# A change to a kernel

A Trainium2 kernel in Tile for eight cores. Each change is traced through the code before it is run; then its result is given, and at the end why.

## The inputs

From the reference program:

~~~python
D_MODEL = 1024
BATCH = 1
SEQ = 512
DEPTH = 2
HEAD_DIM = 64
CONV_CH = 256
CONV_WIDTH = 3
HGRN_HEADS = 4
HGRN_DK = 64
HGRN_DV = 64
HGRN_QK = HGRN_HEADS * HGRN_DK
HGRN_WIDTH = HGRN_HEADS * HGRN_DV
CHUNK = 64
FOX_HEADS = 8
FOX_WIDTH = FOX_HEADS * HEAD_DIM
Q_BLOCK = 128
MIX_WIDTH = CONV_CH + HGRN_WIDTH + FOX_WIDTH
MIX_IN_SIZES = (CONV_CH, CONV_CH, CONV_CH,
                HGRN_QK, HGRN_QK, HGRN_WIDTH, HGRN_WIDTH,
                FOX_WIDTH, FOX_WIDTH, FOX_WIDTH, FOX_HEADS)
MIX_IN = sum(MIX_IN_SIZES)
D_FF = 2816
EPS = 1e-6
MASK_VALUE = -1e30
kernel_name = "hybrid_parallel_conv_hgrn2_fox_macaron"
_drawn_inputs = setup_float32
def setup_float32(seed: int = 0) -> dict:
    key = jax.random.key(0)
    ks = jax.random.split(key, 17)
    nrm = jax.random.normal
    f32 = jnp.float32
    return {
        "x": nrm(ks[0], (BATCH, SEQ, D_MODEL), f32),
        "ffn1_norm": 1.0 + 0.02 * nrm(ks[1], (DEPTH, D_MODEL), f32),
        "ffn1_w_in": nrm(ks[2], (DEPTH, D_MODEL, 2 * D_FF), f32) * D_MODEL ** -0.5,
        "ffn1_w_out": nrm(ks[3], (DEPTH, D_FF, D_MODEL), f32) * D_FF ** -0.5,
        "mix_norm": 1.0 + 0.02 * nrm(ks[4], (DEPTH, D_MODEL), f32),
        "w_mix_in": nrm(ks[5], (DEPTH, D_MODEL, MIX_IN), f32) * D_MODEL ** -0.5,
        "conv_w": nrm(ks[6], (DEPTH, CONV_WIDTH, CONV_CH), f32) * CONV_WIDTH ** -0.5,
        "hgrn_lb_logits": nrm(ks[7], (DEPTH, HGRN_QK), f32),
        "hgrn_out_gain": 1.0 + 0.02 * nrm(ks[8], (DEPTH, HGRN_DV), f32),
        "fox_q_gain": 1.0 + 0.02 * nrm(ks[9], (DEPTH, HEAD_DIM), f32),
        "fox_k_gain": 1.0 + 0.02 * nrm(ks[10], (DEPTH, HEAD_DIM), f32),
        "fox_f_bias": 2.0 + 0.5 * nrm(ks[11], (DEPTH, FOX_HEADS), f32),
        "w_mix_out": nrm(ks[12], (DEPTH, MIX_WIDTH, D_MODEL), f32) * MIX_WIDTH ** -0.5,
        "ffn2_norm": 1.0 + 0.02 * nrm(ks[13], (DEPTH, D_MODEL), f32),
        "ffn2_w_in": nrm(ks[14], (DEPTH, D_MODEL, 2 * D_FF), f32) * D_MODEL ** -0.5,
        "ffn2_w_out": nrm(ks[15], (DEPTH, D_FF, D_MODEL), f32) * D_FF ** -0.5,
    }
def setup_float32(seed=0):
    import zlib
    import numpy as np
    out = dict(_drawn_inputs(seed))
    spreads = {}
    factors = {'ffn1_norm': 3.086,
     'hgrn_out_gain': 6.995,
     'fox_q_gain': 8.0,
     'fox_k_gain': 8.0,
     'ffn2_norm': 5.439}
    for name, (base, spread) in spreads.items():
        noise = np.random.default_rng([zlib.crc32(name.encode()), seed]).standard_normal(out[name].shape)
        drawn = base * np.exp(spread * noise) if base else spread * noise
        out[name] = __import__('jax').numpy.asarray(drawn.astype(out[name].dtype))
    for name, factor in factors.items():
        out[name] = (out[name] * factor).astype(out[name].dtype)
    return out
def setup_inputs():
    return {k: jnp.asarray(v).astype(jnp.bfloat16) for k, v in setup_float32(0).items()}
~~~

## The kernel

This version passes the check below. Parts that the changes do not touch are left out, as marked.

~~~python
import numpy as np
import ml_dtypes
import concourse.bass as bass
from concourse import mybir
BF = mybir.dt.bfloat16
F16 = mybir.dt.float16
F32 = mybir.dt.float32
U16 = mybir.dt.uint16
U8 = mybir.dt.uint8
AF = mybir.ActivationFunctionType
ALU = mybir.AluOpType
AX = mybir.AxisListType
G8 = [list(range(8))]
A8 = ("core_a", "core_b", "hbm")
EPS = 1e-6
FB = [(0, 128), (128, 128), (256, 96)]
N_PHASES = 6
BIAS = 1e6
LOOK = 0
LOOK_COST = 1e5
RESERVE = 2
WARM = 0.7
BANKS = 7
PASSES = 6
def input_shard_spec():
    return {
        "ffn1_norm": (None, A8),
        "ffn2_norm": (None, A8),
        "mix_norm": (None, A8),
        "ffn1_w_out": (None, A8, None),
        "ffn2_w_out": (None, A8, None),
        "w_mix_in": (None, A8, None),
        "conv_w": (None, None, A8),
        "hgrn_lb_logits": (None, ("core_a", "core_b")),
        "hgrn_out_gain": (None, "hbm"),
        "fox_f_bias": (None, A8),
    }
class Bank:
    def __init__(self, bid, like, steps=()):
        self.bid, self.like, self.steps = bid, like, steps
    def _step(self, f):
        return Bank(self.bid, f(self.like), self.steps + (f,))
    def __getitem__(self, i):
        return self._step(lambda a: a[i])
    def rearrange(self, *a, **k):
        return self._step(lambda x: x.rearrange(*a, **k))
    def bitcast(self, dt):
        return self._step(lambda x: x.bitcast(dt))
    def on(self, bank):
        a = bank
        for f in self.steps:
            a = f(a)
        return a
    ap = property(lambda self: self.like.ap)
    offset = property(lambda self: self.like.offset)
    dtype = property(lambda self: self.like.dtype)
    shape = property(lambda self: self.like.shape)
    space = property(lambda self: self.like.space)
    tensor = property(lambda self: self.like.tensor)
def is_ap(x):
    return type(x).__name__ == "AP" or isinstance(x, Bank)
def nbytes(dt):
    return 4 if dt == F32 else 1 if dt == U8 else 2
def in_psum(ap):
    return "PSUM" in str(ap.space)
def region(ap):
    d = ap.ap
    ps, pn = d[0]
    lo = ap.offset % ps
    hi = lo + sum((n - 1) * s for s, n in d[1:]) + 1
    z = nbytes(ap.dtype)
    p0 = ap.offset // ps
    name = ap.bid if isinstance(ap, Bank) else ap.tensor.name
    return name, p0, p0 + pn, lo * z, hi * z
class Op:
    __slots__ = ("eng", "fn", "cost", "lat", "reads", "writes", "preds", "succs", "level", "half", "kind", "start",
                 "ins", "idx", "hooks", "dma", "group", "banks", "done", "queued", "wait")
ENGINES = {"V": "vector", "S": "scalar", "P": "gpsimd", "T": "tensor"}
class Recorder:
    def __init__(self, graph, eng, real):
        self.graph, self.eng, self.real = graph, eng, real
    def __getattr__(self, method):
        def call(**kw):
            return self.graph.add(self.eng, getattr(self.real, method), method, kw)
        return call
class Graph:
    def __init__(self, tc):
        self.tc, self.ops, self.half, self.phase = tc, [], 0, 0
        self.last = {}
        self.bank = {}
        self.where = {}
    def cost(self, eng, method, kw):
# ... lines 93 to 98 left out
        n = 1
        for _, m in out.ap[1:]:
            n *= m
        if eng == "T":
            if method == "matmul":
                c = 1
                for _, m in kw["rhs"].ap[1:]:
                    c *= m
                return max(c, 40) * (0.5 if kw["rhs"].dtype != F32 else 1.3) + 6, 190
            return 73, 190
        if eng == "S":
            return n * 0.833 + (95 if not in_psum(out) else 60) + (93 if "accum_out" in kw else 0), 200
        if eng == "P":
            if method == "tensor_tensor":
                return (290 + 190 * n if kw.get("op") == ALU.pow else n * 2.3 + 90), 130
            return n * (4.0 if method == "tensor_scalar" else 1.05) + 90, 130
        ins = [v for k, v in kw.items() if is_ap(v) and k not in ("out",)]
        if method == "tensor_tensor_scan":
            return n * 2.08 + 50, 130
        if method == "tensor_reduce":
            m = 1
            for _, x in kw["in_"].ap[1:]:
                m *= x
            return m * 1.04 + 65, 130
        if method == "scalar_tensor_tensor":
            return n * 1.04 + 130, 130
        small = all(nbytes(a.dtype) == 2 and not in_psum(a) for a in ins + [out])
        if method == "tensor_tensor":
            return n * (0.52 if small else 1.04) + 66, 130
        if method in ("tensor_copy", "memset"):
            return n * (0.26 if small else 1.04) + 66, 130
        if method == "tensor_scalar":
            return n * (0.26 if small else 0.8) + 66, 130
        return n * 1.04 + 66, 130
    def add(self, eng, fn, method, kw, reads=None, writes=None, cost=None, kind=None, dma=0, hooks=(), args=()):
        op = Op()
        op.group = 2 * self.phase + self.half
        op.eng, op.half, op.kind, op.dma, op.hooks = eng, self.half, kind, dma, list(hooks)
        held = {v.bid for v in kw.values() if isinstance(v, Bank)}
        op.banks = held
        def issue():
            at = lambda v: v.on(self.physical[self.where[v.bid]]) if isinstance(v, Bank) else v
            return fn(*args, **{k: at(v) for k, v in kw.items()})
        op.fn = issue
        if cost is None:
            op.cost, op.lat = self.cost(eng, method, kw)
        else:
            op.cost, op.lat = cost
        if writes is None:
            writes = [kw[k] for k in ("out", "accum_out") if is_ap(kw.get(k))]
        if reads is None:
            reads = [v for k, v in kw.items() if is_ap(v) and k not in ("out", "accum_out")]
            if method == "copy_predicated":
                reads = reads + writes
        op.idx, op.ins, op.start, op.wait = len(self.ops), None, None, 0.0
        op.preds, op.succs = {}, []
        sbuf = lambda a: str(a.space).split(".")[-1] not in ("DRAM",)
        rd = [region(a) for a in reads if sbuf(a)]
        wr = [region(a) for a in writes if sbuf(a)]
        for name, p0, p1, b0, b1 in rd:
            for o, w, q0, q1, c0, c1 in self.last.get(name, ()):
                if w and q0 < p1 and p0 < q1 and c0 < b1 and b0 < c1:
                    self.edge(o, op, o.lat)
        for name, p0, p1, b0, b1 in wr:
            keep = []
            for e in self.last.get(name, ()):
                o, w, q0, q1, c0, c1 = e
                if q0 < p1 and p0 < q1 and c0 < b1 and b0 < c1:
                    self.edge(o, op, o.lat if w else 60)
                    if p0 <= q0 and q1 <= p1 and b0 <= c0 and c1 <= b1:
                        continue
                keep.append(e)
            self.last[name] = keep
            if eng == "T":
                if name in self.bank:
                    self.edge(self.bank[name], op, 0)
                self.bank[name] = op
        for r in rd:
            self.last.setdefault(r[0], []).append((op, False) + r[1:])
        for r in wr:
            self.last.setdefault(r[0], []).append((op, True) + r[1:])
        for o in op.hooks:
            self.edge(o, op, o.lat)
        self.ops.append(op)
        return op
    def edge(self, a, b, lat):
        if a is b:
            return
        if a.eng == b.eng and a.eng == "T":
            lat = 0
        if a.idx not in b.preds or b.preds[a.idx] < lat:
            b.preds[a.idx] = lat
    def schedule(self):
        ops = self.ops
# ... lines 193 to 199 left out
        for _ in range(PASSES):
# ... lines 201 to 204 left out
        _, t, self.order, self.where, starts = best
# ... lines 206 to 208 left out
    def share_dma(self):
        queues = {}
        for o in sorted((o for o in self.ops if o.dma), key=lambda o: o.start):
            queues.setdefault(o.eng, []).append(o)
        free, ready, late = 0.0, {e: 0.0 for e in queues}, 0.0
        while any(queues.values()):
            e = min((e for e in queues if queues[e]), key=lambda e: max(ready[e], queues[e][0].queued))
            o = queues[e].pop(0)
            free = ready[e] = max(free, o.queued) + o.dma
            late = max(late, abs(free - o.done))
            o.wait = free - o.dma - o.queued
        return late
    def place(self):
        ops = self.ops
        self.where = {}
        need = {o.idx: len(o.preds) for o in ops}
        est = {o.idx: 0.0 for o in ops}
        users, done_at = {}, {}
        for o in ops:
            for b in o.banks:
                users[b] = users.get(b, 0) + 1
        left = {}
        for o in ops:
            left[o.group] = left.get(o.group, 0) + 1
        free_at = [0.0] * BANKS
        where = self.where
# ... lines 235 to 240 left out
        def earliest(o, top):
            t = est[o.idx]
            if any(b not in where for b in o.banks):
                idle = sorted(f for f in free_at if f is not None)
                if len(idle) <= (0 if o.group == top else RESERVE):
                    return None
                t = max(t, idle[0])
            return t
        while len(order) < len(ops):
# ... lines 250 to 264 left out
            avail[e].remove(o)
            left[o.group] -= 1
            for b in o.banks:
                if b not in where:
                    idle = [i for i in range(BANKS) if free_at[i] is not None]
                    i = min(idle, key=lambda i: free_at[i])
                    where[b], free_at[i] = i, None
            o.start = t
            end = t + o.cost
            free[e] = end
            if o.dma:
                o.queued = end + (440 if e == "P" else 1400)
                done = o.done = o.queued + o.wait + o.dma
            else:
                done = end
            for b in o.banks:
                users[b] -= 1
                done_at[b] = max(done_at.get(b, 0.0), end + 150)
                if not users[b]:
                    free_at[where[b]] = done_at[b]
# ... lines 285 to 292 left out
    def keep_warm(self, make):
        out, last = [], 0.0
        for o in self.order:
            if o.eng == "T":
                gap = o.start - last
                if gap > 500:
                    out += [(last + 130 * i, make) for i in range(int(gap * WARM / 134))]
                last = o.start + o.cost
            out.append((o.start, o))
        out.sort(key=lambda e: e[0])
        self.order = [e[1] for e in out]
    def emit(self):
        sync = mybir.DependencyInfo(mybir.DependencyClass.Sync, mybir.DependencyReason.DATA)
        for o in self.order:
            if not isinstance(o, Op):
                o()
                continue
            o.ins = o.fn()
            for h in o.hooks:
                self.tc.add_manual_dep(o.ins.ins, h.ins.ins.name, sync, reason="paces the loads")
class Kern:
    def __init__(self, tc, ins, outs):
        self.tc, self.nc, self.ins, self.out = tc, tc.nc, ins, outs[0]
        self.bufs = {}
    def run(self):
        tc, nc = self.tc, self.nc
        with (
            tc.sbuf_pool(name="sb", bufs=1) as sb,
            tc.psum_pool(name="ps", bufs=1) as ps,
        ):
            self.sb = sb
            self.banks = [ps.tile([128, 512], F32, name=f"bank{i}") for i in range(8)]
            self.g = Graph(tc)
            self.V = Recorder(self.g, "V", nc.vector)
            self.S = Recorder(self.g, "S", nc.scalar)
            self.P = Recorder(self.g, "P", nc.gpsimd)
            self.T = Recorder(self.g, "T", nc.tensor)
            self.n_banks = 0
            self.g.physical = [b[:] for b in self.banks]
            self.n_ex = 0
            self.cc = None
            self.shared = []
            self.pid = nc.sync.partition_id()
            self.g.phase = -2
            self.tables()
            self.setup()
            self.body()
            self.g.schedule()
            self.warm = self.buf("warm", [128, 256], BF)
            self.nc.vector.memset(self.warm[:], 0.0)
            if WARM:
                self.g.keep_warm(
                    lambda: nc.tensor.matmul(
                        out=self.banks[7][:, 0:256], lhsT=self.warm[:, 0:128], rhs=self.warm[:], start=True, stop=True
                    )
                )
            with tc.collective(replica_groups=G8, shared_outs=[s for s in self.shared], sems=self.n_ex) as cc:
                self.cc = cc
                with tc.manual_schedule():
                    self.g.emit()
    def buf(self, name, shape, dt):
        if name not in self.bufs:
            self.bufs[name] = self.sb.tile(list(shape), dt, name=name)
        return self.bufs[name]
    def ps(self, h, shape, dt=F32):
        self.n_banks += 1
        b = Bank(self.n_banks, self.banks[0][:])
        if dt != F32:
            b = b.bitcast(dt)
        n = int(np.prod(shape[1:]))
        b = b[:, 0:n]
        if len(shape) == 3:
            b = b.rearrange("p (a b) -> p a b", a=shape[1])
        return b
    def load(self, out, in_, bytes_, hooks=(), eng="D", run=512):
        t = bytes_ / 334.0 * max(1.0, 512 / run)
        real = self.nc.sync if eng == "D" else self.nc.scalar
        return self.g.add(
            eng if eng == "D" else "S", real.dma_start, "dma_start", dict(out=out, in_=in_), cost=(450, 1000), dma=t,
            hooks=hooks,
        )
    def exchange(self, dst, src, pattern, raw=False, hooks=()):
        i = self.n_ex
        self.n_ex += 1
        d, s = (dst.bitcast(U16), src.bitcast(U16)) if raw else (dst, src)
        kw = {"repeat" if "R p S" not in pattern else "rearrange": pattern}
        def go():
            inc = self.cc.remote_dma_broadcast_einops(d, s, remote_sem=self.cc.sems[i], **kw)
            self.cc.wait_inc(self.cc.sems[i], inc, acquire=[dst])
            return self.cc.triggers[-1]
        n = int(np.prod(dst.shape)) * nbytes(dst.dtype)
        return self.g.add(
            "P", go, "exchange", {}, reads=[src], writes=[dst], cost=(100, 400), dma=n / 360.0, hooks=hooks
        )
    def tables(self):
        self.g.add(
            "S", self.nc.scalar.preload_act_table_set, "table", {}, cost=(1283, 0), args=("natural_log_exp_and_others",)
        )
    def act(self, **kw):
        return self.S.activation(**kw)
    def inline(self, arr, dt, name):
        d = self.nc.inline_tensor(np.ascontiguousarray(arr), name=name)
        t = self.buf("c_" + name, arr.shape, dt)
        self.load(t[:], d[:, :], arr.size * nbytes(dt))
        return t
    def setup(self):
        nc, ins, V, P = self.nc, self.ins, self.V, self.P
        pid, buf = self.pid, self.buf
# ... lines 401 to 418 left out
        self.one32 = buf("one32", [128, 128], F32)
        self.fill(self.one32[:], 1.0)
        self.onebf = buf("onebf", [128, 128], BF)
# ... lines 422 to 425 left out
        self.xs = buf("xs", [128, 512], F32)
    def gain(self, nm, hooks=()):
        t = self.buf("g_" + nm, [128, 2], BF)
        self.load(t[:], self.ins[nm].rearrange("l p -> p l"), 30000, hooks=hooks)
        t32 = self.buf("g32_" + nm, [128, 2], F32)
        self.P.tensor_copy(out=t32[:], in_=t[:])
        self.gains[nm] = t32
    def constants(self, hook):
        buf = self.buf
# ... lines 435 to 457 left out
    def state(self):
        buf = self.buf
# ... lines 460 to 463 left out
        self.scm = [buf(f"scm{i}", [128, 128], BF) for i in range(4)]
        self.lfp = [buf(f"lfp{i}", [128, 66], F32) for i in range(4)]
        self.lfs = [buf(f"lfs{i}", [128, 66], F32) for i in range(2)]
        for i in range(4):
            self.fill(self.scm[i][:], 0.0)
            self.fill(self.lfp[i][:], 0.0)
        for t in self.lfs:
            self.fill(t[:], 0.0)
        self.v16 = buf("v16", [128, 4, 162], F16)
        self.u = buf("u", [64, 514], F16)
        self.fill(self.u[32:64, 0:2], 0.0)
        self.carry = buf("carry", [128, 64], BF)
    def fill(self, ap, v):
        self.g.add("P", self.nc.gpsimd.memset, "memset", dict(), args=(ap, v), writes=[ap], reads=[], cost=(200, 130))
    def ffn_weights(self, l, which, hooks, parts=(0, 1, 2)):
        ins, pid, buf = self.ins, self.pid, self.buf
        wi_d, wo_d = ins[f"ffn{which}_w_in"], ins[f"ffn{which}_w_out"]
        if (l, which) == (1, 2):
            wi = buf("stage", [128, 7448], BF)[:, 0:5632].rearrange("p (s k c) -> p s k c", s=2, k=8)
        else:
            wi = buf(f"wi{which}", [128, 2, 8, 352], BF)[:]
        wo = buf(f"wo{which if which == 1 else (l, which)}", [128, 3, 1024], BF)
        for s in range(2):
            if s in parts:
                self.load(
                    wi[:, s],
                    wi_d[l][:, bass.ds(pid * 352 + (s * 2816), 352)].rearrange("(k p) c -> p k c", p=128),
                    720896, hooks=hooks[s],
                )
        if 2 in parts:
            self.load(wo[:, 0:2, :], wo_d[l][0:256, :].rearrange("(j p) c -> p j c", p=128), 524288, hooks=hooks[2])
            self.load(wo[0:96, 2, :], wo_d[l][256:352, :], 196608, hooks=hooks[2])
        self.W[l, which] = (wi, wo)
    def mix_load(self, l, hooks):
        st = self.buf("stage", [128, 7448], BF)
        ws, pk = st[:, 0:3336], st[:, 3336:7448].rearrange("p (r c) -> p r c", r=8)
        self.load(ws, self.ins["w_mix_in"][l], 853000, hooks=hooks)
        self.W[l, "ws"] = ws, pk
    def mix_weights(self, l, hooks=()):
        ws, pk = self.W[l, "ws"]
        cp = self.P.tensor_copy
# ... lines 505 to 520 left out
        wm = self.buf(f"wm{l}", [128, 8, 514], BF)
# ... lines 522 to 526 left out
        self.W[l, "mix"] = (wm, self.W[l, "wmo"])
    def mix_out_weights(self, l, hooks):
        ins, pid = self.ins, self.pid
        wo = self.buf(f"wmo{l}", [128, 1024], BF)
        wod = ins["w_mix_out"][l]
        self.load(wo[0:64, :], wod[bass.ds(pid * 64 + 512, 64), :], 131072, hooks=hooks)
        self.load(wo[64:96, :], wod[bass.ds(pid * 32, 32), :], 65536, hooks=hooks)
        self.load(wo[96:128, :], wod[bass.ds(pid * 32 + 256, 32), :], 65536, hooks=hooks)
        self.W[l, "wmo"] = wo
    def col(self, src, p0, n, name, cols=1):
        t = self.buf(name + "b", [128, cols], BF)
        self.load(t[p0 : p0 + n, :], src, 30000, hooks=self.hook)
        t32 = self.buf(name, [128, cols], F32)
        self.P.tensor_copy(out=t32[p0 : p0 + n, :], in_=t[p0 : p0 + n, :])
        return t32
    def mix_params(self):
        ins, buf, V = self.ins, self.buf, self.V
        self.qg = self.col(ins["fox_q_gain"].rearrange("l p -> p l"), 0, 64, "qg", 2)
        V.tensor_scalar(out=self.qg[0:64, :], in0=self.qg[0:64, :], scalar1=0.125, scalar2=None, op0=ALU.mult)
        self.kg = self.col(ins["fox_k_gain"].rearrange("l p -> p l"), 64, 64, "kg", 2)
        og = buf("ogb", [128, 2, 32], BF)
        for l in range(2):
            self.load(og[:, l, :], ins["hgrn_out_gain"][l : l + 1, :].to_broadcast([128, 32]), 30000, hooks=self.hook)
        self.og = buf("og", [128, 2, 32], F32)
        self.P.tensor_copy(out=self.og[:], in_=og[:])
        cw = self.col(ins["conv_w"].rearrange("l w p -> p (l w)"), 32, 32, "cw", 6)
        self.dcw = buf("dcw", [64, 6, 32], BF)
        for i in range(6):
            self.P.tensor_scalar(
                out=self.dcw[32:64, i, :], in0=self.id_bf[32:64, 32:64], scalar1=cw[32:64, i : i + 1], scalar2=None,
                op0=ALU.mult,
            )
        fb = buf("fbb", [128, 2], BF)
        self.load(fb[:], ins["fox_f_bias"].rearrange("l o -> o l").to_broadcast([128, 2]), 30000, hooks=self.hook)
        self.fb = buf("fb", [128, 2], F32)
        V.tensor_copy(out=self.fb[:], in_=fb[:])
        for p0 in (0, 64):
            self.lg = self.col(ins["hgrn_lb_logits"].rearrange("l p -> p l"), p0, 64, "lg", 2)
    def lower_bounds(self):
        buf, V = self.buf, self.V
        lg, h = self.lg, slice(0, 128)
        d = buf("lbd", [128, 1], F32)
        V.tensor_tensor(out=d[h], in0=lg[h, 0:1], in1=lg[h, 1:2], op=ALU.subtract)
        self.act(out=d[h], in_=d[h], func=AF.Exp)
        V.tensor_scalar(out=d[h], in0=d[h], scalar1=1.0, scalar2=None, op0=ALU.add)
        self.lb = buf("lb", [128, 2], F32)
        self.fill(self.lb[:], 0.0)
        V.reciprocal(out=self.lb[h, 1:2], in_=d[h])
        self.qsc = buf("qsc", [128, 2], F32)
        self.fill(self.qsc[:], 1.0)
        V.tensor_scalar(out=self.qsc[h, :], in0=self.lb[h, :], scalar1=-1.0, scalar2=1.0, op0=ALU.mult, op1=ALU.add)
    def a2a(self, part, h):
        recv = self.recv[h]
        self.exchange(recv[:], part[:], "R p S f -> S p R f")
        return recv
    def reduce(self, recv, h, on_pe):
        V, T = self.V, self.T
# ... lines 584 to 591 left out
        V.tensor_tensor(out=s4, in0=recv[:, 0:4, :], in1=recv[:, 4:8, :], op=ALU.add)
        s2 = half16(1)[:, 0:512].rearrange("p (a b) -> p a b", a=2)
        V.tensor_tensor(out=s2, in0=s4[:, 0:2, :], in1=s4[:, 2:4, :], op=ALU.add)
        s1 = self.buf(f"s1{h}", [128, 256], F32)
        V.tensor_tensor(out=s1[:], in0=s2[:, 0, :], in1=s2[:, 1, :], op=ALU.add)
        return V.tensor_tensor(out=xs, in0=xs, in1=s1[:], op=ALU.add)
    def gather(self, h, gain, fold, xs=None):
        V, T = self.V, self.T
        xs = self.xs[:, h * 256 : h * 256 + 256] if xs is None else xs
        snd = self.buf(f"snd{h}", [128, 256], F16)
        V.tensor_scalar(out=snd[:], in0=xs, scalar1=gain, scalar2=None, op0=ALU.mult)
        ag = self.ag[h]
        self.exchange(ag[:], snd[:], "R p f -> S p R f", raw=True)
        sq = self.buf(f"sq{h}", [128, 256], BF)
        self.act(out=sq[:], in_=xs, func=AF.Square)
        ps = self.ps(h, [128, 256])
        T.matmul(out=ps[0:1, :], lhsT=self.onebf[:, 0:1], rhs=sq[:], start=True, stop=True)
        row = self.buf(f"row{h}", [1, 256], F32)
        self.sent = V.tensor_copy(out=row[:], in_=ps[0:1, :])
        rows = self.rows[h]
        self.exchange(rows[:], row[:], "R p f -> S (R p) f", raw=True)
        return ag, self.inv(rows, h, fold)
    def inv(self, rows, h, fold):
        T = self.T
        n = 386 if fold else 256
        ps = self.ps(h, [128, 386])
        T.matmul(out=ps[:, 0:256], lhsT=self.one32[0:8, :], rhs=rows[:], start=True, stop=True)
        if fold:
            for b in range(2):
                c = slice(b * 128, b * 128 + 128)
                T.matmul(
                    out=ps[b * 64 : b * 64 + 64, 256:384], lhsT=self.one32[0:8, 0:64], rhs=rows[:, c], start=True,
                    stop=True,
                )
            for b in range(2):
                c = slice(b * 128, b * 128 + 128)
                T.matmul(
                    out=ps[:, 384 + b : 385 + b], lhsT=rows[:, c], rhs=self.one32[0:8, 0:1], start=True, stop=True
                )
        ivb = self.buf(f"ivb{h}", [128, 386], F32)
        self.act(out=ivb[:, 0:n], in_=ps[:, 0:n], func=AF.Ln, scale=1.0 / 1024, bias=self.eps[:])
        self.act(out=ivb[:, 0:n], in_=ivb[:, 0:n], func=AF.Exp, scale=-0.5)
        return ivb[:, 384:386], ivb
    def ffn(self, l, which, h, xg, inv):
        T, V, P, act = self.T, self.V, self.P, self.act
        wi, wo = self.W[l, which]
        iv, ivb = inv
        hT = self.buf(f"hT{h}", [128, 3, 256], F16)
        gus = [self.ps(h, [128, 2, 256]) for _ in range(3)]
        def proj(j, s):
            f0, m = FB[j]
            for k in range(8):
                T.matmul(
                    out=gus[j][:m, s, :], lhsT=wi[:, s, k, f0 : f0 + m], rhs=xg[:, k, 0:256],
                    start=k == 0, stop=k == 7,
                )
        gates = []
        for j, (_, m) in enumerate(FB):
            proj(j, 0)
            t = self.buf(f"T{h}{j}", [128, 256], F32)
            sg = self.buf(f"U{h}{j}", [128, 256], F32)
            V.tensor_tensor(out=t[:m], in0=gus[j][:m, 0, :], in1=ivb[:m, 0:256], op=ALU.mult)
            act(out=sg[:m], in_=t[:m], func=AF.Exp, scale=-1.0)
            act(out=sg[:m], in_=sg[:m], func=AF.Ln, bias=1.0)
            act(out=sg[:m], in_=sg[:m], func=AF.Exp, scale=-1.0)
            P.tensor_tensor(out=t[:m], in0=t[:m], in1=ivb[:m, 0:256], op=ALU.mult)
            V.tensor_tensor(out=sg[:m], in0=sg[:m], in1=t[:m], op=ALU.mult)
            gates.append(sg)
        for j, (_, m) in enumerate(FB):
            proj(j, 1)
            V.tensor_tensor(out=hT[:m, j, :], in0=gates[j][:m], in1=gus[j][:m, 1, :], op=ALU.mult)
        if (l, which) == (1, 2):
            return self.last_out(h, hT, wo)
        part = self.buf(f"part{h}", [128, 8, 256], F16)
        for d2 in range(4):
            o = self.ps(h, [128, 2, 256])
            for d in range(2):
                for j, (f0, m) in enumerate(FB):
                    c = (d2 * 2 + d) * 128
                    T.matmul(out=o[:, d, :], lhsT=wo[:m, j, c : c + 128], rhs=hT[:m, j, :], start=j == 0, stop=j == 2)
            self.evac = act(out=part[:, d2 * 2 : d2 * 2 + 2, :], in_=o, func=AF.Copy, scale=0.5)
        return self.a2a(part, h)
    def last_out(self, h, hT, wo):
        T, V, act = self.T, self.V, self.act
# ... lines 676 to 700 left out
    def mix(self, l, h, xg, inv):
        V, P, T, act = self.V, self.P, self.T, self.act
        ps_, buf = self.ps, self.buf
        wm, wmo = self.W[l, "mix"]
        iv, ivb = inv
        H0 = h * 256
        L, Q = slice(0, 64), slice(96, 128)
        HB = (slice(0, 64), slice(64, 128))
        def tile(shape, dt, name, tag=None):
            return buf(tag or f"{name}{h}", shape, dt)
        pf = ps_(h, [128, 256])
        for k in range(8):
            T.matmul(out=pf, lhsT=wm[:, k, 0:128], rhs=xg[:, k, 0:256], start=k == 0, stop=k == 7)
        A = tile([128, 256], F32, "A")
        V.tensor_tensor(out=A[:], in0=pf, in1=ivb[:, 0:256], op=ALU.mult)
        ph = ps_(h, [128, 2, 128])
        for i in (1, 0):
            for tb in range(2):
                for k in range(8):
                    T.matmul(
                        out=ph[HB[tb], i, :], lhsT=wm[:, k, 128 + 64 * i : 192 + 64 * i],
                        rhs=xg[:, k, tb * 128 : tb * 128 + 128], start=k == 0, stop=k == 7,
                    )
        zz, q = tile([128, 128], F32, "zz"), tile([128, 128], F32, "q")
        V.tensor_tensor(out=zz[:], in0=ph[:, 1, :], in1=ivb[:, 256:384], op=ALU.mult)
        V.scalar_tensor_tensor(
            out=q[:], in0=ph[:, 0, :], scalar=self.qsc[:, l : l + 1], in1=ivb[:, 256:384], op0=ALU.mult, op1=ALU.mult
        )
        z = tile([128, 2], F32, "zf")
        for tb in range(2):
            pt = ps_(h, [128, 162])
            for k in range(8):
                T.matmul(
                    out=pt, lhsT=xg[:, k, tb * 128 : tb * 128 + 128], rhs=wm[:, k, 256:418], start=k == 0, stop=k == 7
                )
            ivc = iv[:, tb : tb + 1]
            V.tensor_scalar(
                out=z[:, tb : tb + 1], in0=pt[:, 128:129], scalar1=ivc, scalar2=self.fb[:, l : l + 1],
# ... lines 739 to 745 left out
        V.tensor_tensor(out=A3[:], in0=pv, in1=ivb[:, 0:256], op=ALU.mult)
        hv = self.v16[:, 2 * h : 2 * h + 2, 64:128]
# ... lines 748 to 776 left out
        eb = tile([128, 128], F32, "eb")
# ... lines 778 to 781 left out
        kw = tile([128, 128], BF, "kw")
        kp = tile([128, 128], BF, "kp")
        qp = tile([128, 128], BF, "qp")
        qt = tile([128, 128], BF, "qt")
        kq = tile([128, 3, 128], BF, "kq")
        V.scalar_tensor_tensor(out=kp[:], in0=ek[:], scalar=1e35, in1=k0[:], op0=ALU.min, op1=ALU.mult)
        V.scalar_tensor_tensor(out=qp[:], in0=ex[:, 0, :], scalar=1e35, in1=q[:], op0=ALU.min, op1=ALU.mult)
# ... lines 789 to 798 left out
        sG = tile([128, 2, 32], F32, "sG")
# ... lines 800 to 802 left out
        V.scalar_tensor_tensor(out=na[:], in0=z[:], scalar=-1.0, in1=z[:], op0=ALU.mult, op1=ALU.min)
# ... lines 804 to 806 left out
        for tb in range(2):
# ... lines 808 to 812 left out
        R = slice(64, 66)
        pc = ps_(h, [128, 256])
        before = []
# ... lines 816 to 818 left out
        for tb in range(2):
# ... lines 820 to 834 left out
        sq = tile([128, 256], BF, "qksq")
        P.tensor_tensor(out=sq[:], in0=A[:], in1=A[:], op=ALU.mult)
        pss = ps_(h, [128, 256])
        T.matmul(out=pss, lhsT=self.onebd[:], rhs=sq[:], start=True, stop=True)
# ... lines 839 to 849 left out
        C = slice(32, 64)
        V.tensor_tensor(out=self.u[C, H0 + 2 : H0 + 258], in0=A3[C], in1=A3[64:96], op=ALU.mult)
        pcv = ps_(h, [128, 256])
        for w in range(3):
            T.matmul(
                out=pcv[64:96, :], lhsT=self.dcw[C, 3 * l + w, :], rhs=self.u[C, H0 + w : H0 + w + 256],
                start=w == 0, stop=w == 2,
            )
        V.tensor_tensor(out=y[64:96, :], in0=pcv[64:96, :], in1=A3[Q], op=ALU.mult)
        nb = 2 * h + 2
        pts = buf(f"pts{h}", [128, nb, 256], F16)
        for qb in range(2):
            nk = (2 * h + qb + 1) * 128
# ... lines 863 to 874 left out
            nkb = nk // 128
            ppt = ps_(h, [128, 4, 128])
            for j in range(nkb):
                T.matmul(out=ppt[:, j, :], lhsT=p16[:, j * 128 : j * 128 + 128], rhs=dg[:], start=True, stop=True)
            act(out=pts[:, 0:nkb, qb * 128 : qb * 128 + 128], in_=ppt[:, 0:nkb, :], func=AF.Copy)
        oss = tile([128, 2], F32, "oss")
        junk = tile([128, 64], F32, "ojunk")
        ohs = [ps_(h, [128, 64]) for _ in range(2)]
        for tb in range(2):
            hb, oh = HB[tb], ohs[tb]
            scm = self.scm[2 * h + tb]
            psc = ps_(h, [128, 128])
            T.matmul(out=psc, lhsT=kp[hb], rhs=qp[hb], start=True, stop=True)
            for i, m in enumerate((16, 32, 64)):
                for c in range(0, 128, 2 * m):
                    T.matmul(
                        out=psc[c : c + m, c + m : c + 2 * m], lhsT=kq[hb, i, c : c + m],
                        rhs=kq[hb, i, c + m : c + 2 * m], start=True, stop=True,
                    )
            V.copy_predicated(out=scm[:], mask=self.bmask, data=psc)
            first, last = h == 0 and tb == 0, h == 1 and tb == 1
            T.matmul(out=oh, lhsT=scm[:], rhs=hv[:, tb, :], start=True, stop=first)
            if not first:
                T.matmul(out=oh, lhsT=qt[hb], rhs=self.carry[hb, :], start=False, stop=True)
            if not last:
                pkt = ps_(h, [128, 64], BF)
                T.transpose(out=pkt, in_=kw[hb], identity=self.id_bf[hb, hb])
                kwt = buf(f"kwt{h}{tb}", [128, 64], BF)
                act(out=kwt[:], in_=pkt, func=AF.Copy)
                pu = ps_(h, [128, 64])
                T.matmul(out=pu[hb], lhsT=kwt[:], rhs=hv[:, tb, :], start=True, stop=True)
                nxt = self.carry[HB[1 - tb], :]
                if first:
                    V.tensor_copy(out=nxt, in_=pu[hb])
                else:
                    V.scalar_tensor_tensor(
                        out=nxt, in0=self.carry[hb, :], scalar=eb[hb, 127:128], in1=pu[hb], op0=ALU.mult, op1=ALU.add
                    )
            act(out=junk[:], in_=oh, func=AF.Square, accum_out=oss[:, tb : tb + 1])
        act(out=oss[:], in_=oss[:], func=AF.Ln, scale=1.0 / 64, bias=self.eps[:])
        act(out=oss[:], in_=oss[:], func=AF.Exp, scale=-0.5)
        yt = tile([128, 2, 32], F16, "yt")
        pyt = ps_(h, [128, 256], F16)
        for tb in range(2):
            V.scalar_tensor_tensor(
                out=yt[:, tb, :], in0=ohs[tb][:, 32:64], scalar=oss[:, tb : tb + 1], in1=sG[:, tb, :],
                op0=ALU.mult, op1=ALU.mult,
            )
            T.transpose(out=pyt[Q, tb * 128 : tb * 128 + 128], in_=yt[:, tb, :], identity=self.id16)
        V.tensor_copy(out=y[Q, :], in_=pyt[Q, :])
        pov = ps_(h, [128, 256])
        for j in range(nb):
            c0 = 128 if j == nb - 1 else 0
            T.matmul(
                out=pov[L, c0:256], lhsT=self.v16[:, j, 0:64], rhs=pts[:, j, c0:256],
                start=j == 0, stop=j == nb - 1,
            )
        act(out=y[L, :], in_=pov[L, :], func=AF.Copy)
        part = buf(f"part{h}", [128, 8, 256], F16)
        for d2 in range(4):
            o = ps_(h, [128, 2, 256])
            for d in range(2):
                c = (d2 * 2 + d) * 128
# ... lines 938 to 943 left out
    def prologue(self, h):
        own = self.ps(h, [128, 256], BF)
        for b in range(2):
            self.T.transpose(
                out=own[:, b * 128 : b * 128 + 128], in_=self.xown[:, 2 * h + b, :], identity=self.id_bf[:]
            )
        res = self.gather(h, self.gains["ffn1_norm"][:, 0:1], False, own)
        self.V.tensor_copy(out=self.xs[:, h * 256 : h * 256 + 256], in_=own)
        return res
    def body(self):
        buf = self.buf
        self.recv = [buf(f"recv{h}", [128, 8, 256], F16) for h in range(2)]
        self.ag = [buf(f"ag{h}", [128, 8, 256], F16) for h in range(2)]
        self.rows = [buf(f"rows{h}", [8, 256], F32) for h in range(2)]
        self.shared += [t[:] for t in self.recv + self.ag + self.rows]
        self.last = []
        for q in range(4):
            half = lambda t: t[:, 0:8, (q % 2) * 128 : (q % 2) * 128 + 128]
            part = buf(f"lp{q}", [128, 8, 128], F16)
            recv = buf(f"lr{q}", [128, 8, 128], F16)
            fa = buf(f"fa{q}", [128, 8, 128], BF)
            self.shared += [recv[:], fa[:]]
# ... lines 966 to 972 left out
        self.g.half = 0
        self.ffn_weights(0, 1, [[]] + [hook] * 2)
        self.g.phase = 0
        self.g.half = 1
# ... lines 977 to 982 left out
        for i, (l, w) in enumerate(phases):
# ... lines 984 to 1008 left out
            for h in range(2):
# ... lines 1010 to 1014 left out
                if i == 2 and h == 0:
                    self.ffn_weights(1, 1, [None, None, [self.sent]], [2])
def kernel(tc, ins, outs):
    Kern(tc, ins, outs).run()
~~~

## The check

Each version is built for the chip and then run in the instruction-level simulator with its race detector on. The run must end, and the outputs must be finite and agree with the reference within bounds. A version can fail by a data race, a semaphore race, a deadlock, NaN or inf, wrong values, a read of memory that it has not written, or a refusal by the build. The simulator fills memory that was never written with NaN and refuses most reads of bytes that still belong to an earlier tile. Tile gives a tile its slot at its first write; tiles of one tag take their slots in the order in which the code first writes them, while other ready work may be reordered; a deadlock over slots is found when the kernel is built.

## Change 1, to the kernel above

~~~diff
--- before.py
+++ after.py
@@ -22,6 +22,7 @@
 WARM = 0.7
 BANKS = 7
 PASSES = 6
+SWITCH = 109
 def input_shard_spec():
     return {
         "ffn1_norm": (None, A8),
@@ -74,7 +75,7 @@
     return name, p0, p0 + pn, lo * z, hi * z
 class Op:
     __slots__ = ("eng", "fn", "cost", "lat", "reads", "writes", "preds", "succs", "level", "half", "kind", "start",
-                 "ins", "idx", "hooks", "dma", "group", "banks", "done", "queued", "wait")
+                 "ins", "idx", "hooks", "dma", "group", "banks", "done", "queued", "wait", "mode")
 ENGINES = {"V": "vector", "S": "scalar", "P": "gpsimd", "T": "tensor"}
 class Recorder:
     def __init__(self, graph, eng, real):
@@ -104,10 +105,10 @@
                 c = 1
                 for _, m in kw["rhs"].ap[1:]:
                     c *= m
-                return max(c, 40) * (0.5 if kw["rhs"].dtype != F32 else 1.3) + 6, 190
+                return max(c, 40) * (0.5 if kw["rhs"].dtype != F32 else 1.03) + 6, 190
             return 73, 190
         if eng == "S":
-            return n * 0.833 + (95 if not in_psum(out) else 60) + (93 if "accum_out" in kw else 0), 200
+            return n * 0.833 + (51 if in_psum(kw["in_"]) else 95) + 91 * (is_ap(kw.get("bias")) or is_ap(kw.get("scale"))), 200
         if eng == "P":
             if method == "tensor_tensor":
                 return (290 + 190 * n if kw.get("op") == ALU.pow else n * 2.3 + 90), 130
@@ -121,7 +122,7 @@
                 m *= x
             return m * 1.04 + 65, 130
         if method == "scalar_tensor_tensor":
-            return n * 1.04 + 130, 130
+            return n * 1.04 + (130 if is_ap(kw["scalar"]) else 70), 130
         small = all(nbytes(a.dtype) == 2 and not in_psum(a) for a in ins + [out])
         if method == "tensor_tensor":
             return n * (0.52 if small else 1.04) + 66, 130
@@ -151,6 +152,7 @@
             if method == "copy_predicated":
                 reads = reads + writes
         op.idx, op.ins, op.start, op.wait = len(self.ops), None, None, 0.0
+        op.mode = self.mode(method, kw) if eng == "T" else None
         op.preds, op.succs = {}, []
         sbuf = lambda a: str(a.space).split(".")[-1] not in ("DRAM",)
         rd = [region(a) for a in reads if sbuf(a)]
@@ -181,6 +183,11 @@
             self.edge(o, op, o.lat)
         self.ops.append(op)
         return op
+    def mode(self, method, kw):
+        a = kw["lhsT"] if method == "matmul" else kw["in_"]
+        k, m = a.ap[0][1], int(np.prod([n for _, n in a.ap[1:]]))
+        size = lambda n: 32 if n <= 32 else 64 if n <= 64 else 128
+        return size(k), size(m)
     def edge(self, a, b, lat):
         if a is b:
             return
@@ -224,6 +231,7 @@
         need = {o.idx: len(o.preds) for o in ops}
         est = {o.idx: 0.0 for o in ops}
         users, done_at = {}, {}
+        mode = None
         for o in ops:
             for b in o.banks:
                 users[b] = users.get(b, 0) + 1
@@ -271,6 +279,10 @@
                     where[b], free_at[i] = i, None
             o.start = t
             end = t + o.cost
+            if e == "T":
+                if o.mode != mode:
+                    end += SWITCH
+                mode = o.mode
             free[e] = end
             if o.dma:
                 o.queued = end + (440 if e == "P" else 1400)
@@ -470,9 +482,14 @@
         for t in self.lfs:
             self.fill(t[:], 0.0)
         self.v16 = buf("v16", [128, 4, 162], F16)
-        self.u = buf("u", [64, 514], F16)
-        self.fill(self.u[32:64, 0:2], 0.0)
-        self.carry = buf("carry", [128, 64], BF)
+        self.u = buf("u", [128, 514], F16)
+        self.fill(self.u[:], 0.0)
+        self.carry = [buf(f"carry{i}", [128, 64], BF) for i in range(2)]
+        self.yt = [buf(f"yt{h}", [128, 2, 128], F16) for h in range(2)]
+        for t in self.carry + self.yt:
+            self.fill(t[:], 0.0)
+        self.dcw = buf("dcw", [128, 6, 128], BF)
+        self.fill(self.dcw[:], 0.0)
     def fill(self, ap, v):
         self.g.add("P", self.nc.gpsimd.memset, "memset", dict(), args=(ap, v), writes=[ap], reads=[], cost=(200, 130))
     def ffn_weights(self, l, which, hooks, parts=(0, 1, 2)):
@@ -550,10 +567,9 @@
         self.og = buf("og", [128, 2, 32], F32)
         self.P.tensor_copy(out=self.og[:], in_=og[:])
         cw = self.col(ins["conv_w"].rearrange("l w p -> p (l w)"), 32, 32, "cw", 6)
-        self.dcw = buf("dcw", [64, 6, 32], BF)
         for i in range(6):
             self.P.tensor_scalar(
-                out=self.dcw[32:64, i, :], in0=self.id_bf[32:64, 32:64], scalar1=cw[32:64, i : i + 1], scalar2=None,
+                out=self.dcw[32:64, i, 64:96], in0=self.id_bf[32:64, 32:64], scalar1=cw[32:64, i : i + 1], scalar2=None,
                 op0=ALU.mult,
             )
         fb = buf("fbb", [128, 2], BF)
@@ -605,33 +621,25 @@
         sq = self.buf(f"sq{h}", [128, 256], BF)
         self.act(out=sq[:], in_=xs, func=AF.Square)
         ps = self.ps(h, [128, 256])
-        T.matmul(out=ps[0:1, :], lhsT=self.onebf[:, 0:1], rhs=sq[:], start=True, stop=True)
+        T.matmul(out=ps, lhsT=self.onebf[:], rhs=sq[:], start=True, stop=True)
         row = self.buf(f"row{h}", [1, 256], F32)
         self.sent = V.tensor_copy(out=row[:], in_=ps[0:1, :])
         rows = self.rows[h]
-        self.exchange(rows[:], row[:], "R p f -> S (R p) f", raw=True)
+        self.exchange(rows[0:8, :], row[:], "R p f -> S (R p) f", raw=True)
         return ag, self.inv(rows, h, fold)
     def inv(self, rows, h, fold):
         T = self.T
-        n = 386 if fold else 256
-        ps = self.ps(h, [128, 386])
-        T.matmul(out=ps[:, 0:256], lhsT=self.one32[0:8, :], rhs=rows[:], start=True, stop=True)
+        n = 258 if fold else 256
+        ps = self.ps(h, [128, 258])
+        T.matmul(out=ps[:, 0:256], lhsT=self.one32[:], rhs=rows[:], start=True, stop=True)
         if fold:
             for b in range(2):
                 c = slice(b * 128, b * 128 + 128)
-                T.matmul(
-                    out=ps[b * 64 : b * 64 + 64, 256:384], lhsT=self.one32[0:8, 0:64], rhs=rows[:, c], start=True,
-                    stop=True,
-                )
-            for b in range(2):
-                c = slice(b * 128, b * 128 + 128)
-                T.matmul(
-                    out=ps[:, 384 + b : 385 + b], lhsT=rows[:, c], rhs=self.one32[0:8, 0:1], start=True, stop=True
-                )
-        ivb = self.buf(f"ivb{h}", [128, 386], F32)
+                T.matmul(out=ps[:, 256 + b : 257 + b], lhsT=rows[:, c], rhs=self.one32[:, 0:1], start=True, stop=True)
+        ivb = self.buf(f"ivb{h}", [128, 258], F32)
         self.act(out=ivb[:, 0:n], in_=ps[:, 0:n], func=AF.Ln, scale=1.0 / 1024, bias=self.eps[:])
         self.act(out=ivb[:, 0:n], in_=ivb[:, 0:n], func=AF.Exp, scale=-0.5)
-        return ivb[:, 384:386], ivb
+        return ivb[:, 256:258], ivb
     def ffn(self, l, which, h, xg, inv):
         T, V, P, act = self.T, self.V, self.P, self.act
         wi, wo = self.W[l, which]
@@ -713,19 +721,19 @@
             T.matmul(out=pf, lhsT=wm[:, k, 0:128], rhs=xg[:, k, 0:256], start=k == 0, stop=k == 7)
         A = tile([128, 256], F32, "A")
         V.tensor_tensor(out=A[:], in0=pf, in1=ivb[:, 0:256], op=ALU.mult)
-        ph = ps_(h, [128, 2, 128])
-        for i in (1, 0):
-            for tb in range(2):
-                for k in range(8):
-                    T.matmul(
-                        out=ph[HB[tb], i, :], lhsT=wm[:, k, 128 + 64 * i : 192 + 64 * i],
-                        rhs=xg[:, k, tb * 128 : tb * 128 + 128], start=k == 0, stop=k == 7,
-                    )
+        ph = ps_(h, [128, 256])
+        for k in range(8):
+            T.matmul(out=ph, lhsT=wm[:, k, 128:256], rhs=xg[:, k, 0:256], start=k == 0, stop=k == 7)
         zz, q = tile([128, 128], F32, "zz"), tile([128, 128], F32, "q")
-        V.tensor_tensor(out=zz[:], in0=ph[:, 1, :], in1=ivb[:, 256:384], op=ALU.mult)
-        V.scalar_tensor_tensor(
-            out=q[:], in0=ph[:, 0, :], scalar=self.qsc[:, l : l + 1], in1=ivb[:, 256:384], op0=ALU.mult, op1=ALU.mult
-        )
+        for tb in range(2):
+            tok = slice(tb * 128, tb * 128 + 128)
+            V.tensor_tensor(out=zz[HB[tb]], in0=ph[64:128, tok], in1=ivb[64:128, tok], op=ALU.mult)
+        for tb in range(2):
+            tok = slice(tb * 128, tb * 128 + 128)
+            V.scalar_tensor_tensor(
+                out=q[HB[tb]], in0=ph[L, tok], scalar=self.qsc[L, l : l + 1], in1=ivb[L, tok], op0=ALU.mult,
+                op1=ALU.mult,
+            )
         z = tile([128, 2], F32, "zf")
         for tb in range(2):
             pt = ps_(h, [128, 162])
@@ -852,7 +860,7 @@
         pcv = ps_(h, [128, 256])
         for w in range(3):
             T.matmul(
-                out=pcv[64:96, :], lhsT=self.dcw[C, 3 * l + w, :], rhs=self.u[C, H0 + w : H0 + w + 256],
+                out=pcv, lhsT=self.dcw[:, 3 * l + w, :], rhs=self.u[:, H0 + w : H0 + w + 256],
                 start=w == 0, stop=w == 2,
             )
         V.tensor_tensor(out=y[64:96, :], in0=pcv[64:96, :], in1=A3[Q], op=ALU.mult)
@@ -880,53 +888,58 @@
         oss = tile([128, 2], F32, "oss")
         junk = tile([128, 64], F32, "ojunk")
         ohs = [ps_(h, [128, 64]) for _ in range(2)]
+        pscs = [ps_(h, [128, 128]) for _ in range(2)]
+        group = []
         for tb in range(2):
-            hb, oh = HB[tb], ohs[tb]
-            scm = self.scm[2 * h + tb]
-            psc = ps_(h, [128, 128])
-            T.matmul(out=psc, lhsT=kp[hb], rhs=qp[hb], start=True, stop=True)
+            hb, psc = HB[tb], pscs[tb]
+            for c in range(0, 128, 32):
+                group.append((psc[c : c + 32, c : c + 32], kp[hb, c : c + 32], qp[hb, c : c + 32]))
             for i, m in enumerate((16, 32, 64)):
                 for c in range(0, 128, 2 * m):
-                    T.matmul(
-                        out=psc[c : c + m, c + m : c + 2 * m], lhsT=kq[hb, i, c : c + m],
-                        rhs=kq[hb, i, c + m : c + 2 * m], start=True, stop=True,
-                    )
+                    for d in range(0, m, 32):
+                        e = c + d + min(m, 32)
+                        group.append((psc[c + d : e, c + m : c + 2 * m], kq[hb, i, c + d : e], kq[hb, i, c + m : c + 2 * m]))
+        for out, a, b_ in group:
+            T.matmul(out=out, lhsT=a, rhs=b_, start=True, stop=True)
+        pkt = ps_(h, [128, 128], BF)
+        T.transpose(out=pkt, in_=kw[:], identity=self.id_bf[:])
+        kwt = buf(f"kwt{h}", [128, 128], BF)
+        act(out=kwt[:], in_=pkt, func=AF.Copy)
+        for tb in range(2):
+            hb, oh, psc, carry = HB[tb], ohs[tb], pscs[tb], self.carry[tb]
+            scm = self.scm[2 * h + tb]
             V.copy_predicated(out=scm[:], mask=self.bmask, data=psc)
             first, last = h == 0 and tb == 0, h == 1 and tb == 1
-            T.matmul(out=oh, lhsT=scm[:], rhs=hv[:, tb, :], start=True, stop=first)
             if not first:
-                T.matmul(out=oh, lhsT=qt[hb], rhs=self.carry[hb, :], start=False, stop=True)
+                T.matmul(out=oh, lhsT=qt[:], rhs=carry[:], start=True, stop=False)
+            T.matmul(out=oh, lhsT=scm[:], rhs=hv[:, tb, :], start=first, stop=True)
             if not last:
-                pkt = ps_(h, [128, 64], BF)
-                T.transpose(out=pkt, in_=kw[hb], identity=self.id_bf[hb, hb])
-                kwt = buf(f"kwt{h}{tb}", [128, 64], BF)
-                act(out=kwt[:], in_=pkt, func=AF.Copy)
                 pu = ps_(h, [128, 64])
-                T.matmul(out=pu[hb], lhsT=kwt[:], rhs=hv[:, tb, :], start=True, stop=True)
-                nxt = self.carry[HB[1 - tb], :]
+                T.matmul(out=pu, lhsT=kwt[:], rhs=hv[:, tb, :], start=True, stop=True)
+                nxt = self.carry[1 - tb][HB[1 - tb], :]
                 if first:
                     V.tensor_copy(out=nxt, in_=pu[hb])
                 else:
                     V.scalar_tensor_tensor(
-                        out=nxt, in0=self.carry[hb, :], scalar=eb[hb, 127:128], in1=pu[hb], op0=ALU.mult, op1=ALU.add
+                        out=nxt, in0=carry[hb, :], scalar=eb[hb, 127:128], in1=pu[hb], op0=ALU.mult, op1=ALU.add
                     )
             act(out=junk[:], in_=oh, func=AF.Square, accum_out=oss[:, tb : tb + 1])
         act(out=oss[:], in_=oss[:], func=AF.Ln, scale=1.0 / 64, bias=self.eps[:])
         act(out=oss[:], in_=oss[:], func=AF.Exp, scale=-0.5)
-        yt = tile([128, 2, 32], F16, "yt")
+        yt = self.yt[h]
         pyt = ps_(h, [128, 256], F16)
         for tb in range(2):
             V.scalar_tensor_tensor(
-                out=yt[:, tb, :], in0=ohs[tb][:, 32:64], scalar=oss[:, tb : tb + 1], in1=sG[:, tb, :],
+                out=yt[:, tb, 96:128], in0=ohs[tb][:, 32:64], scalar=oss[:, tb : tb + 1], in1=sG[:, tb, :],
                 op0=ALU.mult, op1=ALU.mult,
             )
-            T.transpose(out=pyt[Q, tb * 128 : tb * 128 + 128], in_=yt[:, tb, :], identity=self.id16)
+            T.transpose(out=pyt[:, tb * 128 : tb * 128 + 128], in_=yt[:, tb, :], identity=self.id16)
         V.tensor_copy(out=y[Q, :], in_=pyt[Q, :])
         pov = ps_(h, [128, 256])
         for j in range(nb):
             c0 = 128 if j == nb - 1 else 0
             T.matmul(
-                out=pov[L, c0:256], lhsT=self.v16[:, j, 0:64], rhs=pts[:, j, c0:256],
+                out=pov[:, c0:256], lhsT=self.v16[:, j, 0:128], rhs=pts[:, j, c0:256],
                 start=j == 0, stop=j == nb - 1,
             )
         act(out=y[L, :], in_=pov[L, :], func=AF.Copy)
@@ -954,7 +967,10 @@
         buf = self.buf
         self.recv = [buf(f"recv{h}", [128, 8, 256], F16) for h in range(2)]
         self.ag = [buf(f"ag{h}", [128, 8, 256], F16) for h in range(2)]
-        self.rows = [buf(f"rows{h}", [8, 256], F32) for h in range(2)]
+        self.rows = [buf(f"rows{h}", [128, 256], F32) for h in range(2)]
+        for t in self.rows:
+            self.g.half = 0
+            self.fill(t[:], 0.0)
         self.shared += [t[:] for t in self.recv + self.ag + self.rows]
         self.last = []
         for q in range(4):
~~~

### Trace

1. Hunks in order.
   - `SWITCH`, `Op.mode`, `Graph.mode` and the cost terms are planner figures only; `place` adds 109 to a PE op's end when its mode differs from that of the PE op before.
   - `state()`: `u` becomes [128,514], `carry` two tiles, `yt{h}` [128,2,128], `dcw` [128,6,128], all zero-filled. `mix_params` writes `dcw[32:64, i, 64:96]`.
   - `gather`/`inv`: full 128×128 ones, `rows` [128,256] with `exchange` into `rows[0:8, :]`, `ivb` [128,258].
   - `mix`: one `ph` of 256 columns; full-array `pcv`, `pyt`, `pov`; two `pscs` banks with 32-row pieces; one `pkt`/`kwt`; reordered `oh` group.
   - `body`: `rows` get a zero fill.

2. Planner. `mode` reads `kw["lhsT"]` or `kw["in_"]`; the printed T calls are matmul and transpose, and each supplies its name. `op.mode` is set for every op, `None` off PE. The scalar cost reads `kw["in_"]`, present in every printed `act`; the table load and DMA carry explicit costs and skip `cost`. No dependency is lost: edges come from regions, and `emit` still issues under Tile's own tracking.

3. Does `inv` count anything extra? `one32` is filled whole. `rows` 0..7 hold eight partial sums and 8..127 the fill's zeros, so a K=128 product gives the same sum. The fold columns 256 and 257 come from `rows[:, c]` with a ones column, M=128, N=1. Each `start=True` clears bits, not data, as the Trainium skill's PSUM page states; columns 0:256 are already final. The activation reads 0:258, all written. `return ivb[:, 256:258]` matches `iv[:, tb:tb+1]`.

4. `gather` multiplies by `self.onebf[:]`, where column 0 alone was used. The tile is [128,128]; its fill is among left-out lines. Only row 0 of `ps` is copied, and that row depends on column 0 alone, so the value stands.

5. Can the fill of `rows` meet a peer's write? The fill and the exchanges are both issued by `emit` inside `tc.collective`, with `rows` in `shared_outs`. The graph's write-after-write edge puts the fill before this core's own exchange. A peer's write needs this core's ready signal; in later phases the same buffer is rewritten after local matmuls read it, so that signal already has to follow local accesses of the destination. The fill is one more local access. The Trainium skill does not say how the signal is built, so this remains a modest risk.

6. `ph`. Weight columns 128:192 were i=0 (q) and 192:256 i=1 (z), so rows 0:64 are q and 64:128 z, columns the 256 tokens. `zz[HB[0]]` takes `ph[64:128, 0:128]`, `zz[HB[1]]` takes tokens 128:256: the old layout. `ivb` rows are equal across partitions, so `ivb[64:128, tok]` replaces 256:384 correctly. `qsc[L]` serves both halves because `lg` is loaded identically at p0 = 0 and 64. Each instruction has one PSUM input.

7. Convolution. `dcw` is nonzero only at rows 32:64, columns 64:96; `u` outside 32:64 is zero. Output rows 64:96 therefore hold the old sum. `u[32:64, 0:2]` stays zero as the left halo. `dcw` must exist before `mix_params`; the calls to both are in left-out lines, so that order is not visible.

8. `psc`, counted for one tb. Four diagonal 32×32 pieces. m=16: c=0,32,64,96, d=0, e=c+16, output `psc[c:c+16, c+16:c+32]`. m=32: c=0,64, rows c:c+32, columns c+32:c+64. m=64: c=0, d=0 and 32, rows 0:32 and 32:64, columns 64:128. Together every position on or above the diagonal is covered, each by the same operands as before. Starts are 0/32/64/96. The m=16 overwrite follows its diagonal piece on PE, where matmuls complete in program order per the skill's TensorE page.

9. Blocks below the diagonal, such as `psc[32:64, 0:32]`, are no longer written, yet `copy_predicated` names all of `psc`. Is that an unwritten read? The physical bank is one long-lived tile, so no earlier tile owns its bytes. Before the first mix, the two halves of the first FFN allocate six `gus` and eight full [128,2,256] outputs over seven banks, chosen by oldest `free_at`; the prologue and `inv` add full-height writes. Every bank should have been written. Stale values reach `scm` only where `bmask` is set; its fill is left out, but the old code left raw `kp`·`qp` products below the diagonal, so a causal mask is implied.

10. Row tiles: tb=0 uses partitions 0:64, tb=1 64:128. Would they share a bank? `pscs` gives each its own `Bank`, hence distinct physical banks whenever both are live.

11. State. `pkt` is the transpose of all of `kw`: columns 0:64 belong to tb 0, 64:128 to tb 1. `pu` rows `hb` hold the old product. Trip h=0, tb=0: `carry[1][64:128]` is written. h=0, tb=1: `qt[:]`·`carry[1]` sees zero rows 0:64, so only its own half counts; `carry[0][0:64]` is written. h=1, tb=0 reads `carry[0]`; h=1, tb=1 reads `carry[1]` and writes nothing. The zero rows are never rewritten in layer 1. Finite `qt` is needed for zero products; its lines are left out, but for h=1 both halves were operands before.

12. The `oh` group: not first gives `start=True` on the carry product, then `start=False` on `scm`. First gives one `start=True`. `self.bank` keeps PE order within the bank, and no other group opens there.

13. `yt` columns 96:128 transpose into rows 96:128, read by `y[Q, :]`; zeros elsewhere. `pov` uses `v16[:, j, 0:128]`: columns 64:128 are `hv`, written for the same blocks and used in `oh`; only `pov[L]` is read. For j=nb-1 the write covers 128:256, accumulating on j=0.

14. Could seven banks lock up? Both `pscs` drain without needing another bank, `pkt` likewise. `oh` 1 starts with the carry product, so its bank is taken after `pu` 0 has been used. With two reserved banks the top group can go psc, `pu`, `oh` in turn. The `place` loop is partly left out. Space: about +128 carry, +768 `yt`, +1152 `dcw`, +128 `kwt`, −1024 `ivb`; small.

15. Weighing: no certain fault was met. The riskiest new access is the fill of the peer-written `rows`, held by its being a tracked access of a `shared_outs` tile before the exchange; next is the partly written `psc`, covered by the earlier writes of step 9. The forecast is that the version passes.

Verdict before the run: it passes the check (chance of passing: 73 in 100).

### Result

The version failed with a data race.

~~~text
concourse.bass_interp.WorkerRaceCondition: Worker process crashed during simulation: 1 (exit code 1), 2 (exit code 1), 3 (exit code 1), 4 (exit code 1), 5 (exit code 1), 6 (exit code 1), 7 (exit code 1), 8 (exit code 1)
Worker 1 raised bass_rust.RaceCondition: Multi-core race on rows1_125: prior op issued by core 0, current op issued by core 3 (detected on core 0)
WRITE(rows1_125) without proper synchronization with prior op WRITE(rows1_125) which is core 0 Pool instruction #7, but this WRITE is only synchronized with core 0 Pool instructions through #4.
Prior Instruction I-309 :  PL Memset out=[dt.float32@rows1_125_set:[[256, 128], [1, 256]]] mode=Const constant=0  layer=timed_kernel
Current Instruction I-374 :  PL RemoteDMABroadcastHostgenTriggerAnt wait:S[DVE_88]>=5 out=[dt.uint16@rows1_125_set:[[512, 8], [1, 512]]] in=[dt.uint16@row1_144_set:[[512, 1], [1, 512]]] contiguous_bytes=1024 remote_sem=104 remote_sem_name=collective_3_88 local_sem_update=SyncUpdate(sync_type='semaphore', id=159, ant_name='DMAHOSTGEN2_88', update_mode='sem-add-imm', update_value=16, update_reg=None) src_stride_d=0 src_stride_i=0 src_stride_j=0 dst_stride_s=262144 dst_stride_i=0 dst_stride_j=0 dim_i=1 dim_j=1 dst_shared=False cce=0 cce_dtype=0 replica_group_size=8 port_peer_only=False  layer=tim [cut]
Prior Instruction Traceback:
File "kernel.py", line 1034, in kernel
Kern(tc, ins, outs).run()
File "kernel.py", line 364, in run
self.g.emit()
File "kernel.py", line 322, in emit
o.ins = o.fn()
File "kernel.py", line 142, in issue
return fn(*args, **{k: at(v) for k, v in kw.items()})
Current Instruction Traceback:
File "kernel.py", line 1034, in tile_ow
~~~

## Trying a fix

The prior write is core 0's own Memset of all 128 partitions of `rows1`, Pool instruction #7. The current write is core 3's broadcast into its first eight partitions, ordered only after core 0's Pool instructions through #4; its line is cut. The loop over `self.rows` that calls `self.fill` set this off. Core 3's first row exchange needs its own `row`, and nothing printed makes it wait for core 0's fill. Step 5 leaned on a ready signal after that fill; the order shown ends earlier. `rows0` has the same slip. A repair can keep local fills off the peer-written tiles. Padding a private tile does so without relying on when the signal leaves, and keeps the K=128 products that a return to `one32[0:8, :]` would lose.

~~~diff
--- before.py
+++ after.py
@@ -630,4 +630,7 @@
     def inv(self, rows, h, fold):
         T = self.T
+        pad = self.rowz[h]
+        self.V.tensor_copy(out=pad[0:8, :], in_=rows[:])
+        rows = pad
         n = 258 if fold else 256
         ps = self.ps(h, [128, 258])
@@ -968,6 +971,7 @@
         self.recv = [buf(f"recv{h}", [128, 8, 256], F16) for h in range(2)]
         self.ag = [buf(f"ag{h}", [128, 8, 256], F16) for h in range(2)]
-        self.rows = [buf(f"rows{h}", [128, 256], F32) for h in range(2)]
-        for t in self.rows:
+        self.rows = [buf(f"rows{h}", [8, 256], F32) for h in range(2)]
+        self.rowz = [buf(f"rowz{h}", [128, 256], F32) for h in range(2)]
+        for t in self.rowz:
             self.g.half = 0
             self.fill(t[:], 0.0)
~~~

No local write touches `rows` any more; the only local access is the copy after each exchange, and the next rewrite should follow it through `ivb` and the later exchanges, as it followed the matmuls before. `rowz` keeps zeros in partitions 8 to 127. The cost is two tiles of 1 KiB per partition. The remaining risks are that space and a fault the race hid, chiefly in the unwritten blocks of `psc`; both look small. Chance of passing: 83 in 100.

The patched version passed the check.

The run confirms that, with the fill on the private `rowz`, the reported race is gone and the outputs agree with the reference; the patched version was not run on a chip. The patch cures the fault by removing the local write from both peer-written tiles, without adding order between cores. It gives up two tiles of space and adds one Vector copy per `inv` call. The K=128 products stay. Keeping the fills off the peer-written tiles is one repair, not the only one: a fill that every peer's first write is ordered behind would be safe too. The message names `rows1` alone; that `rows0` has the same slip is read from the code.

## Why change 1 failed

The rule that decides the case comes from the message: a peer's write must be synchronized with this core's earlier write of the same bytes. `self.g.emit()` issues the fill inside `with tc.collective(...)`, and the graph's edges order it only before this core's own accesses. `acquire=[dst]` likewise makes only the receiver's later accesses wait and holds no peer back. Before the change, no printed line wrote `rows` locally.

On a chip a late fill would wipe rows that had arrived, but neither the code nor the message shows one that late (not run): core 3 sends only after its loads, transposes, square, matmul and copy, and #7 is three Pool instructions past #4, so likely only the checker objects.

The trace in hindsight. Step 5 reached the right place and closed it wrongly. It wrote that "a peer's write needs this core's ready signal" and that the fill is "one more local access", then left it as a modest risk. It assumed a signal renewed for each exchange. The order in later phases more likely comes from the data flow between cores, which says nothing about a first local write.

Step 15 then named "a tracked access of a `shared_outs` tile before the exchange" as what held the risk. That edge ties the fill to this core's own send only; core 3's send has no edge in core 0's graph.

The printed code pointed to it: `go()` contains a broadcast and a `wait_inc` with `acquire=[dst]`, and `emit` runs inside the collective. The patched version passes with the partly written `psc` and the other zero fills unchanged, so the race on `rows` hid no second fault that this check finds.

To carry over. When a change adds a local write to a buffer that peers write by remote DMA, look for what orders each peer's first write behind it. A local dependency edge to this core's own exchange, or `acquire=` on the receiver, does not.
